# A change to a kernel

A Trainium2 kernel in Tile. Each change is traced through the code before it is run; then its result is given, and at the end why.

## The inputs

From the reference program:

~~~python
D_MODEL = 1024
BATCH = 1
SEQ = 256
DEPTH = 2
DEC_BATCH = 1
DEC_SEQ = 1024
PAST_LEN = 256
GRID_W = 64
D_MIX = D_MODEL
HEAD_DIM = 64
ATT_W = D_MIX // 2
N_HEADS = ATT_W // HEAD_DIM
N_KV = 2
GQA_G = N_HEADS // N_KV
KV_W = N_KV * HEAD_DIM
Q_BLOCK = 128
ROPE_BASE = 10000.0
LRU_W = D_MIX // 4
LRU_BLOCKS = 4
LRU_BS = LRU_W // LRU_BLOCKS
LRU_C = 8.0
LRU_CONV = 4
HY_W = D_MIX // 4
HY_CONV = 3
HY_BANDS = 16
HY_FEAT = 2 * HY_BANDS + 1
HY_FILT_HID = 64
HY_DECAY_FAST = 0.3
HY_DECAY_SLOW = 1.5
HY_DECAY_TARGET = 1e-2
D_FF = -(-8 * D_MODEL // (3 * 256)) * 256
EPS = 1e-6
OFF_K = ATT_W
OFF_V = OFF_K + KV_W
OFF_LX = OFF_V + KV_W
OFF_LG = OFF_LX + LRU_W
OFF_HY = OFF_LG + LRU_W
D_IN = OFF_HY + 3 * HY_W
kernel_name = 'hybrid_dit_attn_rglru_hyena_step'
~~~

The reference program's inputs, by name, type and shape:

~~~text
x_prompt: float32 [1, 256, 1024]
x_sample: float32 [1, 1024, 1024]
cache_k: float32 [1, 2, 256, 2, 64]
cache_v: float32 [1, 2, 256, 2, 64]
state_lru: float32 [1, 2, 2, 256]
c: float32 [1, 1024]
c_ctx: float32 [1024]
w_mod: float32 [2, 1024, 6144]
b_mod: float32 [2, 6144]
norm1_w: float32 [2, 1024]
norm2_w: float32 [2, 1024]
w_in: float32 [2, 1024, 2048]
q_norm_w: float32 [2, 64]
k_norm_w: float32 [2, 64]
lru_conv_w: float32 [2, 4, 256]
lru_conv_b: float32 [2, 256]
lru_gate_w: float32 [2, 2, 2, 4, 64, 64]
lru_gate_b: float32 [2, 2, 2, 256]
lru_lambda: float32 [2, 2, 256]
hy_conv_w: float32 [2, 3, 768]
hy_filt_w1: float32 [2, 33, 64]
hy_filt_b1: float32 [2, 64]
hy_filt_w2: float32 [2, 64, 64]
hy_filt_b2: float32 [2, 64]
hy_filt_w3: float32 [2, 64, 1024]
hy_filt_b3: float32 [2, 1024]
hy_skip: float32 [2, 2, 256]
w_out: float32 [2, 1024, 1024]
ffn_w1: float32 [2, 1024, 2816]
ffn_w3: float32 [2, 1024, 2816]
ffn_w2: float32 [2, 2816, 1024]
~~~

## The kernel

This version passes the check below. Parts that the changes do not touch are left out, as marked.

~~~python
import math
from contextlib import ExitStack, contextmanager
import numpy as np
import concourse.bass as bass
import concourse.tile as tile
from concourse import mybir
from concourse._compat import with_exitstack
F32 = mybir.dt.float32
F32R = mybir.dt.float32r
I32 = mybir.dt.int32
AF = mybir.ActivationFunctionType
ALU = mybir.AluOpType
AX = mybir.AxisListType
PSUM = bass.MemoryType.PSUM
DRAM = bass.MemoryType.DRAM
D = 1024
DEPTH = 2
SEQ = 256
LAT = 1024
PAST = 256
D_IN = 2048
D_FF = 2816
NFF = D_FF // 128
EPS = 1e-6
WBUFS, SBUFS = 4, 3
TCARGS = {"schedule_with_timeline_sim": True}
FT = 3
QT, SB = 3, 5
HOLD = 3
KPIECES = (4, 6, 0, 2)
KORDER = (4, 5, 6, 7, 0, 1, 2, 3)
PE, QX = 4, 2
MORDER = (6, 8, 7, 9, 10, 11, 4, 0, 12, 5, 1, 13, 2, 14, 3, 15)
PROWS = {}
def _rows():
    r = 0
    for name, n in (
        ("norm1_w", 8), ("norm2_w", 8), ("b_mod", 48), ("q_norm_w", 1), ("k_norm_w", 1),
        ("lru_conv_w", 8), ("lru_conv_b", 2), ("lru_gate_b", 8), ("lru_lambda", 4),
        ("hy_conv_w", 18), ("hy_skip", 4), ("state_lru", 4), ("hy_filt_b1", 1), ("hy_filt_b2", 1),
    ):
        PROWS[name] = r
        r += n
    return r
NROWS = _rows()
class Stream:
    pass
class Net:
    def __init__(self, ctx, tc, a):
        self.ctx, self.tc, self.nc, self.a = ctx, tc, tc.nc, a
    def pool(self, name, bufs=1, side=None, space=None, stack=None):
        kw = {}
        if side:
            kw["side"] = side
        if space is not None:
            kw["space"] = space
        return (stack or self.ctx).enter_context(self.tc.tile_pool(name=name, bufs=bufs, **kw))
    def setup(self):
        nc, a = self.nc, self.a
        self.gp = self.pool("glob", side="right")
        self.dp = self.pool("dram", space=DRAM)
        self.wp = self.pool("wts", side="right")
        self.psc = self.pool("psc", bufs=2, space=PSUM)
        g = self.gp
        self.ident = g.tile([128, 128], F32, name="ident")
        nc.sync.dma_start(self.ident, a["c_ident"])
        self.ones2 = g.tile([128, 4], F32, name="ones2")
        nc.sync.dma_start(self.ones2, a["c_ones"])
        self.lat, self.ctxs = Stream(), Stream()
        for s, n, t in ((self.lat, "l", LAT), (self.ctxs, "c", SEQ)):
            s.n, s.T, s.lat = n, t, n == "l"
            s.N = min(512, t)
            s.blks = [(i, s.N) for i in range(0, t, s.N)]
            s.h, s.x = {}, {}
            s.cond = 0 if s.lat else 1
            s.xd = [self.dp.tile([128, 8, s.N], F32, name=f"xd_{n}{i}") for i in range(len(s.blks))]
            s.pT = [self.dp.tile([D_IN, t], F32, name=f"pT_{n}{l}") for l in range(DEPTH)]
            nk = t + (PAST if n == "l" else 0)
            s.nk = nk
            s.qd = [self.dp.tile([8, 128, t], F32, name=f"qd_{n}{l}") for l in range(DEPTH)]
            s.kd = [self.dp.tile([128, 4, nk], F32, name=f"kd_{n}{l}") for l in range(DEPTH)]
            s.vd = [self.dp.tile([nk, 128], F32, name=f"vd_{n}{l}") for l in range(DEPTH)]
            s.fe = [self.dp.tile([2, t // 128, 128, 512], F32, name=f"fe_{n}{l}") for l in range(DEPTH)]
            s.mix = [self.dp.tile([D, t], F32, name=f"mix_{n}{l}") for l in range(DEPTH)]
            s.kf = [
                [self.dp.tile([s.T // 256, 128, 2, 512], F32, name=f"kf_{n}{l}{o}") for o in range(2)]
                for l in range(DEPTH)
            ]
        self.all = [(s, bi, b0, N) for s in (self.lat, self.ctxs) for bi, (b0, N) in enumerate(s.blks)]
        self.cols = [g.tile([128, NROWS], F32, name=f"cols{l}") for l in range(DEPTH)]
        self.modc = [g.tile([128, 2, 48], F32, name=f"modc{l}") for l in range(DEPTH)]
        self.nA = [[g.tile([128, 2, 8], F32, name=f"nA{l}_{j}") for j in range(2)] for l in range(DEPTH)]
    @contextmanager
    def psum(self, **tags):
        self.ltags = tags
        with self.tc.tile_pool(name="psl", bufs=1, space=PSUM) as self.psl:
            yield
    def ps_l(self, name, shape=(128, 512), tag="l"):
        if tag not in self.ltags:
            tag = "l"
        return self.psl.tile(list(shape), F32, tag=tag, name=name, bufs=self.ltags[tag])
    def ps_c(self, name, shape=(128, 512)):
        return self.psc.tile(list(shape), F32, tag="c", name=name)
    def ps(self, s, name, shape=(128, 512), tag="l"):
        return self.ps_l(name, shape, tag) if s.lat else self.ps_c(name, shape)
    def mm3(self, ps, wh, wl, xh, xl, first, last):
        mm = self.nc.tensor.matmul
        mm(ps, wh, xh, start=first, stop=False)
        mm(ps, wh, xl, start=False, stop=False)
        mm(ps, wl, xh, start=False, stop=last)
    def split(self, src, hi, lo, eng=None):
        nc = self.nc
        nc.scalar.activation(hi, src, AF.Copy)
        (eng or nc.vector).tensor_tensor(lo, src, hi.bitcast(F32), ALU.subtract)
    def rsqrt(self, pool, v, n, tag):
        nc = self.nc
        shp = [128, n]
        i1 = pool.tile(shp, I32, tag=tag + "i", name=tag + "i", bufs=2)
        nc.vector.tensor_scalar(i1, v.bitcast(I32), 1, None, ALU.logical_shift_right)
        i2 = pool.tile(shp, I32, tag=tag + "j", name=tag + "j", bufs=2)
        nc.vector.tensor_scalar(i2, i1, -1.0, float(0x5F3759DF), ALU.mult, ALU.add)
        r = i2.bitcast(F32)
        for k in range(4):
            t = pool.tile(shp, F32, tag=tag + "t", name=tag + "t", bufs=2)
            nc.vector.tensor_tensor(t, r, r, ALU.mult)
            nc.vector.scalar_tensor_tensor(t, t, -0.5, v, ALU.mult, ALU.mult)
            r2 = pool.tile(shp, F32, tag=f"{tag}r{k % 2}", name=f"{tag}r{k % 2}", bufs=2)
            nc.vector.scalar_tensor_tensor(r2, t, 1.5, r, ALU.add, ALU.mult)
            r = r2
        return r
    def params(self, pool):
        nc, a = self.nc, self.a
        for l in range(DEPTH):
            rows = pool.tile([128, 128], F32, tag="prow", name="prow")
            nc.vector.memset(rows, 0.0)
            def put(name, ap):
                r = PROWS[name]
                nc.sync.dma_start(rows[r:r + ap.shape[0], :ap.shape[1]], ap)
            for name in ("norm1_w", "norm2_w", "b_mod"):
                put(name, a[name][l].rearrange("(r p) -> r p", p=128))
            for name in ("q_norm_w", "k_norm_w", "hy_filt_b1", "hy_filt_b2"):
                put(name, a[name][l:l + 1, :])
            for name in ("q_norm_w", "k_norm_w"):
                r = PROWS[name]
                nc.sync.dma_start(rows[r:r + 1, 64:128], a[name][l:l + 1, :])
            put("lru_conv_w", a["lru_conv_w"][l].rearrange("k (r p) -> (k r) p", p=128))
            put("lru_conv_b", a["lru_conv_b"][l].rearrange("(r p) -> r p", p=128))
            put("lru_gate_b", a["lru_gate_b"][l].rearrange("d g (r p) -> (d g r) p", p=128))
            put("lru_lambda", a["lru_lambda"][l].rearrange("d (r p) -> (d r) p", p=128))
            put("hy_conv_w", a["hy_conv_w"][l].rearrange("k (r p) -> (k r) p", p=128))
            put("hy_skip", a["hy_skip"][l].rearrange("o (r p) -> (o r) p", p=128))
            put("state_lru", a["state_lru"][0, l].rearrange("d (r p) -> (d r) p", p=128))
            ps = self.ps_c("pp", (128, 128))
            nc.tensor.transpose(ps, rows, self.ident)
            nc.vector.tensor_copy(self.cols[l], ps[:, :NROWS])
    def col(self, l, name, i=0, n=1):
        r = PROWS[name] + i
        return self.cols[l][:, r:r + n]
    def conds(self, pool):
        nc, a = self.nc, self.a
        cr = pool.tile([16, 128], F32, name="cr")
        nc.sync.dma_start(cr[0:8], a["c"][0].rearrange("(r p) -> r p", p=128))
        nc.sync.dma_start(cr[8:16], a["c_ctx"].rearrange("(r p) -> r p", p=128))
        ps = self.ps_c("cps", (128, 16))
        nc.tensor.transpose(ps, cr, self.ident[:16, :16])
        cc = pool.tile([128, 16], F32, name="cc")
        nc.vector.tensor_copy(cc, ps)
        th = pool.tile([128, 16], F32, name="cth")
        nc.scalar.activation(th, cc, AF.Tanh, scale=0.5)
        sc = pool.tile([128, 16], F32, name="csc")
        nc.vector.scalar_tensor_tensor(sc, th, 1.0, cc, ALU.add, ALU.mult)
        nc.vector.tensor_scalar(sc, sc, 0.5, None, ALU.mult)
        self.cst = self.gp.tile([128, 8, 4], F32R, name="cst")
        sv = sc.rearrange("p (c k) -> p k c", k=8)
        nc.vector.tensor_copy(self.cst[:, :, 0:2], sv)
        nc.vector.tensor_tensor(self.cst[:, :, 2:4], sv, self.cst[:, :, 0:2].bitcast(F32), ALU.subtract)
        self.md = [self.dp.tile([4, 6144], F32, name=f"md{l}") for l in range(DEPTH)]
    def mods(self, l, n, new, psf, eng=None):
        nc, a = self.nc, self.a
        ps = psf("mps")
        for kk in range(4):
            src = a["w_mod"][l][kk * 256:(kk + 1) * 256, n * 512:(n + 1) * 512].rearrange("(k p) n -> p k n", p=128)
            w = self.wtile(src, (2, 512), eng or (nc.vector if kk % 2 else nc.gpsimd))
            for h in range(2):
                for k in range(2):
                    nc.tensor.matmul(ps[:4], self.cst[:, 2 * kk + k], w[:, h, k],
                                     start=(kk == 0 and h == 0 and k == 0), stop=(kk == 3 and h == 1 and k == 1))
        row = new([4, 512])
        nc.scalar.activation(row, ps[:4], AF.Copy)
        nc.sync.dma_start(self.md[l][:, n * 512:(n + 1) * 512], row)
        if n == 3:
            self.mods_fin(l, 0, 16, new, psf)
        elif n == 11:
            self.mods_fin(l, 16, 48, new, psf)
    def mods_fin(self, l, r0, r1, new, psf):
        nc = self.nc
        n = r1 - r0
        mh = new([2 * n, 2, 128])
        for c in range(2):
            nc.sync.dma_start(mh[c * n:(c + 1) * n],
                              self.md[l].rearrange("(h c) (r p) -> c r h p", c=2, p=128)[c, r0:r1])
        ms = new([2 * n, 128])
        nc.vector.tensor_tensor(ms, mh[:, 0], mh[:, 1], ALU.add)
        ps = psf("mtp", (128, 2 * n))
        nc.tensor.transpose(ps, ms, self.ident[:2 * n, :2 * n])
        for c in range(2):
            nc.vector.tensor_tensor(self.modc[l][:, c, r0:r1], ps[:, c * n:(c + 1) * n],
                                    self.col(l, "b_mod", r0, n), ALU.add)
            for j, nm in ((0, "norm1_w"), (1, "norm2_w")):
                o = 8 + 24 * j
                if r0 <= o < r1:
                    nc.vector.scalar_tensor_tensor(
                        self.nA[l][j][:, c], self.modc[l][:, c, o:o + 8], 1.0, self.col(l, nm, 0, 8),
                        ALU.add, ALU.mult)
    def mod(self, l, s, i, m):
        return self.modc[l][:, s.cond, i * 8 + m:i * 8 + m + 1]
    def x_new(self, s, bi, xp, bufs=1):
        s.x[bi] = xp.tile([128, 8, s.N], F32, tag="x_" + s.n, name="x_" + s.n, bufs=bufs)
    def load_x(self, s, src, pool, xp, bi):
        nc = self.nc
        self.x_new(s, bi, xp)
        for t in range(bi * s.N // 128, (bi + 1) * s.N // 128):
            o = t * 128 % s.N
            xr = self.wp.tile([128, D], F32, tag="wst", name="xr", bufs=SBUFS)
            nc.sync.dma_start(xr, src[0, t * 128:(t + 1) * 128, :])
            for h in range(2):
                ps = self.ps(s, "xps")
                for j in range(4):
                    d = h * 4 + j
                    nc.tensor.transpose(ps[:, j * 128:(j + 1) * 128], xr[:, d * 128:(d + 1) * 128], self.ident)
                nc.scalar.activation(
                    s.x[bi][:, h * 4:h * 4 + 4, o:o + 128],
                    ps.rearrange("p (d t) -> p d t", d=4), AF.Copy)
            if o + 128 == s.N:
                for d in range(8):
                    self.ss_add(s, pool, s.ss[bi], s.x[bi][:, d], d)
    def store_y(self, s, dst, pool, tag, bufs):
        nc = self.nc
        for t in range(s.T // 128):
            yr = pool.tile([128, D], F32, tag=tag, name="yr", bufs=bufs)
            for h in range(2):
                ps = self.ps(s, "yps")
                for j in range(4):
                    d = h * 4 + j
                    nc.tensor.transpose(ps[:, j * 128:(j + 1) * 128], s.x[t * 128 // s.N][:, d, t * 128 % s.N:t * 128 % s.N + 128], self.ident)
                nc.scalar.activation(yr[:, h * 512:(h + 1) * 512], ps, AF.Copy)
            nc.sync.dma_start(dst[0, t * 128:(t + 1) * 128, :], yr)
    def ss_new(self, s, pool):
        return [pool.tile([128, 2, N], F32, tag="ss" + s.n, name="ss", bufs=len(s.blks)) for _, N in s.blks]
    def ss_add(self, s, pool, ss, xs, d):
        nc = self.nc
        if d < 2:
            nc.scalar.activation(ss[:, d], xs, AF.Square)
        else:
            sq = pool.tile(list(xs.shape), F32, tag="ft", name="sq", bufs=FT)
            nc.scalar.activation(sq, xs, AF.Square)
            h = 0 if d % 3 == 0 else 1
            (nc.gpsimd if h else nc.vector).tensor_tensor(ss[:, h], ss[:, h], sq, ALU.add)
    def norm(self, s, l, j, bi, hp, tp):
        nc = self.nc
        b0, N = s.blks[bi]
        nt = N // 128
        ss, x = s.ss[bi], s.x[bi]
        hh = hp.tile([128, 8, N], F32R, tag="hh" + s.n, name="hh", bufs=2 * len(s.blks))
        hl = hp.tile([128, 8, N], F32R, tag="hh" + s.n, name="hl", bufs=2 * len(s.blks))
        p1 = self.ps(s, "nps1", (128, 2 * nt))
        for t in range(nt):
            for h in range(2):
                nc.tensor.matmul(p1[:, 2 * t:2 * t + 2], ss[:, h, t * 128:(t + 1) * 128], self.ones2[:, 0:2],
                                 start=h == 0, stop=h == 1)
        v = tp.tile([128, 2 * nt], F32, tag="nv", name="nv")
        nc.vector.tensor_scalar(v, p1, 1.0 / D, EPS, ALU.mult, ALU.add)
        r = self.rsqrt(tp, v, 2 * nt, "nr")
        p2 = self.ps(s, "nps2", (128, N))
        for t in range(nt):
            nc.tensor.matmul(p2[:, t * 128:(t + 1) * 128], r[:, 2 * t:2 * t + 1].to_broadcast([128, 128]),
                             self.ident, start=True, stop=True)
        for d in range(8):
            A, B = self.nA[l][j][:, s.cond, d:d + 1], self.mod(l, s, 3 * j, d)
            t = tp.tile([128, N], F32, tag="ft", name="nt", bufs=FT)
            nc.vector.scalar_tensor_tensor(t, x[:, d], A, p2, ALU.mult, ALU.mult)
            if d % 2 == 0:
                nc.scalar.activation(hh[:, d], t, AF.Identity, bias=B)
                nc.vector.scalar_tensor_tensor(hl[:, d], t, B, hh[:, d].bitcast(F32), ALU.add, ALU.subtract)
            else:
                nc.scalar.activation(t, t, AF.Identity, bias=B)
                self.split(t, hh[:, d], hl[:, d], nc.gpsimd)
        s.h[bi] = (hh, hl)
    def wtile(self, src, shp=(8, 128), eng=None):
        nc = self.nc
        st = self.wp.tile([128, *shp], F32, tag="wst", name="wst", bufs=SBUFS)
        nc.sync.dma_start(st, src)
        w = self.wp.tile([128, 2, *shp], F32R, tag="whl", name="whl", bufs=WBUFS)
        self.split(st, w[:, 0], w[:, 1], eng or nc.gpsimd)
        return w
    def w_in(self, l, pool):
        nc = self.nc
        self.cache_prep(self.lat, l, pool)
        self.rope = {}
        for b0, N in self.lat.blks:
            self.rope[b0] = pool.tile([128, 2, N], F32, tag="cs", name="cs", bufs=2)
            nc.sync.dma_start(self.rope[b0], self.a["c_rope"][:, :, b0:b0 + N])
        for m in MORDER:
            w = self.wtile(self.a["w_in"][l][:, m * 128:(m + 1) * 128].rearrange("(k p) m -> p k m", p=128))
            es = []
            for b in self.all:
# ... lines 307 to 311 left out
                e = pool.tile([128, N], F32, tag="pe", name="pe", bufs=PE)
# ... lines 313 to 322 left out
    def w_out(self, l, hp, tp):
        nc = self.nc
        h = {}
        for s, bi, b0, N in self.all:
            hh = hp.tile([128, 8, N], F32R, tag="hh" + s.n, name="mh", bufs=2 * len(s.blks))
            hl = hp.tile([128, 8, N], F32R, tag="hh" + s.n, name="ml", bufs=2 * len(s.blks))
            mv = s.mix[l].rearrange("(k p) t -> p k t", p=128)
            for k0 in KPIECES:
                st = tp.tile([128, 2, N], F32, tag="gl", name="mst", bufs=3)
# ... lines 332 to 334 left out
        def one(m, w, s, bi, b0, N):
            hh, hl = h[s, bi]
            ps = self.ps(s, "ops", (128, N))
            for i, k in enumerate(KORDER):
                self.mm3(ps, w[:, 0, k], w[:, 1, k], hh[:, k], hl[:, k], i == 0, i == 7)
            xs = s.x[bi][:, m]
            nc.vector.scalar_tensor_tensor(xs, ps, self.mod(l, s, 2, m), xs, ALU.mult, ALU.add)
            self.ss_add(s, tp, s.ss[bi], xs, m)
        def wt(m):
            return self.wtile(self.a["w_out"][l][:, m * 128:(m + 1) * 128].rearrange("(k p) m -> p k m", p=128))
        for m in range(8 - HOLD):
            w = wt(m)
# ... lines 347 to 353 left out
    def ffn(self, l, hp, pool, last, mods):
        nc, a = self.nc, self.a
        for c in range(NFF):
# ... lines 357 to 361 left out
            def up(s, bi, b0, N):
                hh, hl = s.h[bi]
                gb = pool.tile([128, 2, N], F32R, tag="g" + s.n, name="g", bufs=3 if s.lat else 1)
# ... lines 365 to 367 left out
                else:
                    pb = self.ps(s, "puv", (128, 2, 256))
                    pu, pv = pb[:, 0], pb[:, 1]
                for w, p in ((w1, pu), (w3, pv)):
                    for k in range(8):
                        self.mm3(p, w[:, 0, k], w[:, 1, k], hh[:, k], hl[:, k], k == 0, k == 7)
                t = pool.tile([128, N], F32, tag="ft", name="ft", bufs=FT)
# ... lines 375 to 382 left out
                    ps = self.ps(s, "py", (128, per, N))
# ... lines 384 to 397 left out
                    def nx(s, bi, b0, N):
                        self.norm(s, l + 1, 0, bi, hp, pool)
                        if s.lat:
                            nc.sync.dma_start(s.xd[bi], s.x[bi])
# ... lines 402 to 406 left out
    def head_norm(self, es, wc, pool):
# ... lines 408 to 411 left out
        for (s, bi, b0, n), e in es:
            sq = pool.tile([128, n], F32, tag="qt", name="qsq", bufs=QT)
# ... lines 414 to 418 left out
        v = pool.tile([128, c], F32, tag="qv", name="qv", bufs=2)
# ... lines 420 to 422 left out
        for (s, bi, b0, n), e in es:
# ... lines 424 to 430 left out
            if s.lat:
                cs = self.rope[b0]
                sh = pool.tile([128, n], F32, tag="qt", name="qsh", bufs=QT)
# ... lines 434 to 437 left out
            outs.append((s, b0, n, e))
        return outs
    def q_post(self, l, mt, es, pool):
        nc = self.nc
        wc = pool.tile([128, 1], F32, tag="qw", name="qw", bufs=2)
        nc.vector.tensor_scalar(wc, self.col(l, "q_norm_w"), 0.125, None, ALU.mult)
        for s, b0, n, qn in self.head_norm(es, wc, pool):
            for hd in range(2):
                qx = pool.tile([128, n], F32R, tag="qx", name="qx", bufs=QX)
                r = slice(64 * hd, 64 * hd + 64)
                o = slice(64 - 64 * hd, 128 - 64 * hd)
                nc.scalar.activation(qx[r], qn[r], AF.Copy)
                nc.vector.tensor_tensor(qx[o], qn[r], qx[r].bitcast(F32), ALU.subtract)
                nc.sync.dma_start(s.qd[l][2 * mt + hd, :, b0:b0 + n], qx.bitcast(F32))
    def k_store(self, s, l, kn, c0, n, pool):
        nc = self.nc
        for kv in range(2):
            r = slice(64 * kv, 64 * kv + 64)
            o = slice(64 - 64 * kv, 128 - 64 * kv)
            kh = pool.tile([128, n], F32R, tag="qx", name="kh", bufs=QX)
            kl = pool.tile([128, n], F32R, tag="qx", name="kl", bufs=QX)
# ... lines 459 to 464 left out
    def k_post(self, l, es, pool):
        nc, a = self.nc, self.a
        for s, b0, n, kn in self.head_norm(es, self.col(l, "k_norm_w"), pool):
            self.k_store(s, l, kn, b0 + s.nk - s.T, n, pool)
            if not s.lat:
                ps = self.ps(s, "kps", (128, 256))
                for t in range(2):
                    nc.tensor.transpose(ps[:, t * 128:(t + 1) * 128], kn[:, t * 128:(t + 1) * 128], self.ident)
                ko = pool.tile([128, 256], F32, tag="qt", name="ko", bufs=QT)
                nc.scalar.activation(ko, ps, AF.Copy)
                nc.sync.dma_start(a["new_k"][0, l].rearrange("(t p) h d -> p t (h d)", p=128),
                                  ko.rearrange("p (t c) -> p t c", t=2))
    def v_post(self, s, l, e, b0, n, pool):
        nc, a = self.nc, self.a
        nt = n // 128
        ps = self.ps(s, "vps", (128, nt, 128), "q")
        for t in range(nt):
            nc.tensor.transpose(ps[:, t], e[:, t * 128:(t + 1) * 128], self.ident)
        vt = pool.tile([128, nt, 128], F32, tag="qt", name="vt", bufs=QT)
        nc.scalar.activation(vt, ps, AF.Copy)
        r0 = b0 + s.nk - s.T
        nc.sync.dma_start(s.vd[l][r0:r0 + n].rearrange("(t p) c -> p t c", p=128), vt)
        if not s.lat:
            nc.sync.dma_start(a["new_v"][0, l].rearrange("(t p) h d -> p t (h d)", p=128), vt)
    def cache_prep(self, s, l, pool):
        nc, a = self.nc, self.a
        ck = pool.tile([128, 2, 128], F32, tag="qt", name="ck", bufs=QT)
        nc.sync.dma_start(ck, a["cache_k"][0, l].rearrange("(t p) h d -> p t (h d)", p=128))
        ps = self.ps(s, "ckp", (128, 256), "q")
        for t in range(2):
            nc.tensor.transpose(ps[:, t * 128:(t + 1) * 128], ck[:, t], self.ident)
        cks = pool.tile([128, 256], F32, tag="qt", name="cks", bufs=QT)
        nc.scalar.activation(cks, ps, AF.Copy)
        self.k_store(s, l, cks, 0, PAST, pool)
    def attention(self, s, l, pool):
        nc, a = self.nc, self.a
        NK = s.nk
# ... lines 502 to 504 left out
        for kv in range(2):
            kt = pool.tile([128, 2, NK], F32R, name=f"kt{kv}" + s.n)
            nc.sync.dma_start(kt.bitcast(F32), s.kd[l][:, 2 * kv:2 * kv + 2])
            vx = pool.tile([128, nkt, 128], F32, name=f"vx{kv}" + s.n)
# ... lines 509 to 516 left out
        U = 256
        for mt in range(4):
            kv = mt // 2
            for b0, n in s.blks:
                qs = []
                for hd in range(2):
                    qx = pool.tile([128, n], F32R, tag="qx", name="qx", bufs=3 if s.lat else 4)
                    nc.sync.dma_start(qx.bitcast(F32), s.qd[l][2 * mt + hd, :, b0:b0 + n])
                    qs.append(qx)
                for q0 in range(0, n, U):
                    po = self.attn_pair(s, pool, kts[kv], vxs[kv], qs, q0, U) if not s.lat else []
                    for hd in range(2 if s.lat else 0):
                        sb = pool.tile([128, nkt, U], F32, tag="sb", name="sb", bufs=SB)
# ... lines 530 to 537 left out
                        mx = pool.tile([128, U], F32, tag="mx", name="mx", bufs=2)
                        nc.vector.tensor_reduce(mx, sb.rearrange("p t q -> p q t"), AX.X, ALU.max)
                        ma = pool.tile([128, U], F32, tag="ma", name="ma", bufs=2)
# ... lines 541 to 549 left out
                    lt = pool.tile([128, U], F32, tag="lt", name="lt", bufs=2)
                    ot = pool.tile([128, U], F32, tag="ot", name="ot", bufs=2)
# ... lines 552 to 558 left out
    def attn_pair(self, s, pool, kt, vx, qs, q0, U):
        nc = self.nc
        sb = pool.tile([128, 2, 2, U], F32, tag="sb", name="sb", bufs=1)
# ... lines 562 to 568 left out
        mx = pool.tile([128, 2, U], F32, tag="mx", name="mx", bufs=2)
        nc.vector.tensor_reduce(mx, sb.rearrange("p h t q -> p h q t"), AX.X, ALU.max)
        ma = pool.tile([128, 2, U], F32, tag="ma", name="ma", bufs=2)
# ... lines 572 to 576 left out
        for hd in range(2):
# ... lines 578 to 580 left out
            po.append(o)
        return po
    def dwconv(self, out, xp, wcols, T, bias=None):
        nc = self.nc
        if bias is None:
            nc.vector.tensor_scalar(out, xp[:, 0:T], wcols[0], None, ALU.mult)
        else:
            nc.vector.tensor_scalar(out, xp[:, 0:T], wcols[0], bias, ALU.mult, ALU.add)
        for k in range(1, len(wcols)):
            nc.vector.scalar_tensor_tensor(out, xp[:, k:k + T], wcols[k], out, ALU.mult, ALU.add)
    def lru_consts(self):
        nc, a = self.nc, self.a
        self.sp2 = []
        for l in range(DEPTH):
            lam = self.col(l, "lru_lambda", 0, 4)
            t = {k: self.gp.tile([128, 4], F32, tag="sp" + k, name="sp" + k) for k in "abcdefg"}
# ... lines 597 to 608 left out
            sp = self.gp.tile([128, 3, 4], F32, name=f"sp2_{l}")
# ... lines 610 to 614 left out
        for l in range(DEPTH):
            gb = self.gp.tile([128, 8], F32, name=f"gb5_{l}")
            nc.vector.tensor_scalar(gb, self.col(l, "lru_gate_b", 0, 8), 0.5, None, ALU.mult)
            self.gb5.append(gb)
    def lru(self, s, l, pool):
        nc, a = self.nc, self.a
        T = s.T
        for ct in range(2):
            gw = pool.tile([128, 2, 2, 128], F32, tag="gw", name="gw")
# ... lines 624 to 628 left out
            xp = pool.tile([128, T + 3], F32, tag="xp", name="xp", bufs=1)
# ... lines 630 to 632 left out
            xc = pool.tile([128, T], F32, tag="xc", name="xc", bufs=1)
# ... lines 634 to 636 left out
            for d in range(2):
                su, u, r4, gx = (pool.tile([128, T], F32, tag="l" + c, name="l" + c) for c in "abcd")
# ... lines 639 to 658 left out
                h = pool.tile([128, T], F32, tag="lb" if d else "lh", name="lh")
# ... lines 660 to 668 left out
            gl = pool.tile([128, T], F32, tag="la", name="gl")
# ... lines 670 to 679 left out
    def sin(self, pool, dst, ps, bias, n, tag):
        nc = self.nc
        C1, C2 = 6.28125, 2 * math.pi - 6.28125
        M = 12582912.0
        x = pool.tile([64, n], F32, tag=tag + "x", name=tag + "x")
        nc.vector.tensor_scalar(x, ps, bias, None, ALU.add)
        k = pool.tile([64, n], F32, tag=tag + "k", name=tag + "k")
# ... lines 687 to 692 left out
    def filt_taps(self, s, l, pool, tag):
        nc, a = self.nc, self.a
        T, N = s.T, s.N
        nt = T // 128
        z = pool.tile([33, T], F32, tag="h2", name="z")
        nc.sync.dma_start(z, a["c_z" + s.n])
        w1 = pool.tile([33, 64], F32, tag="fw1", name="fw1")
        nc.sync.dma_start(w1, a["hy_filt_w1"][l])
        w2 = pool.tile([64, 64], F32, tag="fw2", name="fw2")
        nc.sync.dma_start(w2, a["hy_filt_w2"][l])
        w3 = pool.tile([65, 1024], F32, tag="fw3", name="fw3")
        nc.sync.dma_start(w3[0:64], a["hy_filt_w3"][l])
        nc.sync.dma_start(w3[64:65], a["hy_filt_b3"][l:l + 1, :])
        h1 = pool.tile([64, T], F32, tag="h1", name="h1")
# ... lines 707 to 710 left out
        h2 = pool.tile([65, T], F32, tag="h2", name="h2")
# ... lines 712 to 716 left out
        for t in range(nt):
            dec = pool.tile([128, 256], F32, tag="dec", name="dec", bufs=2)
            nc.sync.dma_start(dec, a["c_dec" + s.n][t])
            b2 = pool.tile([128, 2, 256], F32, tag="b2", name="b2", bufs=2)
            e2 = pool.tile([128, 2, 2, 256], F32, tag="e2", name="e2", bufs=2)
# ... lines 722 to 728 left out
                nc.vector.tensor_tensor(e2[:, 0, o], ps[:, 0], b2[:, o], ALU.add)
                nc.vector.tensor_tensor(e2[:, 1, o], ps[:, 0], b2[:, o], ALU.subtract)
            ev = e2.rearrange("p a o c -> p (a o) c")
            nc.gpsimd.tensor_tensor(ev, ev, dec.unsqueeze(1).to_broadcast([128, 4, 256]), ALU.mult)
            nc.sync.dma_start(s.fe[l].rearrange("c t p n -> t p c n")[t], e2.rearrange("p a o c -> p a (o c)"))
    def filt_spec(self, s, pool):
        nc, a = self.nc, self.a
        nt = s.T // 128
        nh = max(1, nt // 2)
        nm = s.T // 256
        dt = F32R if s.lat else F32
        nhl = 2 if s.lat else 1
        for c in range(2):
            eos = {}
            for l in range(DEPTH):
                for par in range(2):
                    eo = pool.tile([128, nhl, nh, 512], dt, tag="eo" + s.n, name="eo", bufs=5)
                    for i in range(nh):
                        if s.lat:
                            st = pool.tile([128, 512], F32, tag="eos", name="eos", bufs=2)
                            nc.sync.dma_start(st, s.fe[l][c, par * nh + i])
                            self.split(st, eo[:, 0, i], eo[:, 1, i])
                        else:
                            nc.sync.dma_start(eo[:, 0, i], s.fe[l][c, par * nh + i])
                    eos[l, par] = eo
            for m in range(nm):
                fc = pool.tile([128, nhl, nt, 128], dt, tag="fc" + s.n, name="fc", bufs=2)
                (nc.gpsimd if s.lat else nc.sync).dma_start(fc.rearrange("p b c d -> p (b c d)"), a["c_fc" + s.n][m, c])
                for l in range(DEPTH):
                    pss = []
                    for par in range(2):
                        eo = eos[l, par]
                        ps = self.ps_l("fp4")
                        for i in range(nh):
                            t = par * nh + i
                            if s.lat:
                                self.mm3(ps, fc[:, 0, t], fc[:, 1, t], eo[:, 0, i], eo[:, 1, i], i == 0, i == nh - 1)
                            else:
                                nc.tensor.matmul(ps, fc[:, 0, t], eo[:, 0, i], start=i == 0, stop=i == nh - 1)
                        pss.append(ps)
                    od = pool.tile([128, 512], F32, tag="od", name="od", bufs=1)
                    nc.scalar.activation(od, pss[1], AF.Copy)
                    kt = pool.tile([128, 2, 512], F32, tag="ktl", name="ktl", bufs=1)
                    pe = pss[0].rearrange("p (o c) -> p o c", o=2)
                    ov = od.rearrange("p (o c) -> p o c", o=2)
                    nc.vector.tensor_tensor(kt[:, :, 0:256], pe, ov, ALU.add)
                    nc.vector.tensor_tensor(kt[:, :, 256:512], pe, ov, ALU.subtract)
                    for o in range(2):
                        nc.sync.dma_start(s.kf[l][o][m, :, c], kt[:, o])
    def long_conv(self, s, l, o, v, pa, pb, pc, fin):
        nc, a = self.nc, self.a
        T, H = s.T, s.T // 2
        r = s.lat
        dt = F32R if r else F32
        nhl = 2 if r else 1
        nt = max(1, H // 128)
        nm = T // 256
        tp = min(2, nt)
        X = pb.tile([128, nhl, nt, 2, 2, 128], dt, tag="X", name="X")
        Q = H // 2
        for ct in range(2):
            pm = pa.tile([128, 2, H], F32, tag="pm", name="pm", bufs=2)
            vt = v[ct]
            ev, er = vt[:, 0:H:2], vt[:, T - 1:H:-2]
            od, orr = vt[:, 1:H:2], vt[:, T - 2:H - 1:-2]
            nc.gpsimd.tensor_tensor(pm[:, 0, 0:Q], ev, er, ALU.add)
            nc.gpsimd.tensor_tensor(pm[:, 0, Q:H], od, orr, ALU.add)
            nc.vector.tensor_tensor(pm[:, 1, 0:Q], ev, er, ALU.subtract)
            nc.vector.tensor_tensor(pm[:, 1, Q:H], orr, od, ALU.subtract)
            for t0 in range(0, nt, tp):
                ps = self.ps(s, "xps", (128, tp, 2, 128))
                for t in range(tp):
                    for c in range(2):
                        nc.tensor.transpose(ps[:, t, c], pm[:, c, (t0 + t) * 128:(t0 + t + 1) * 128], self.ident)
                nc.scalar.activation(X[:, 0, t0:t0 + tp, :, ct], ps, AF.Copy)
                if r:
                    nc.vector.tensor_tensor(X[:, 1, t0:t0 + tp, :, ct], ps, X[:, 0, t0:t0 + tp, :, ct].bitcast(F32),
                                            ALU.subtract)
        Xf = X.rearrange("p h t c k j -> p h t (c k j)")
        DE = [pc.tile([128, nhl, nm, 512], dt, tag=f"DE{c}", name=f"DE{c}") for c in range(2)]
        for m in range(nm):
            kt = pb.tile([128, 2, 512], F32, tag="kt", name="kt")
            nc.sync.dma_start(kt, s.kf[l][o][m])
            fw = pc.tile([128, 2, nhl, nt, 128], dt, tag="cst", name="fw", bufs=4 if r else 2)
            (nc.gpsimd if r else nc.sync).dma_start(fw.rearrange("p a b c d -> p (a b c d)"), a["c_fw" + s.n][m])
            ab = []
            for c in range(2):
                ps = self.ps(s, "abps")
                for t in range(nt):
                    if r:
                        self.mm3(ps, fw[:, c, 0, t], fw[:, c, 1, t], Xf[:, 0, t], Xf[:, 1, t], t == 0, t == nt - 1)
                    else:
                        nc.tensor.matmul(ps, fw[:, c, 0, t], Xf[:, 0, t], start=t == 0, stop=t == nt - 1)
                ab.append(ps)
            A = ab[0].rearrange("p (h c) -> p h c", h=2)
            B = ab[1].rearrange("p (h c) -> p h c", h=2)[:, ::-1, :]
            Kc = kt[:, 0].rearrange("p (h c) -> p h c", h=2)
            Ks = kt[:, 1].rearrange("p (h c) -> p h c", h=2)
            for c, ops in enumerate((((A, Kc), (B, Ks)), ((B, Kc), (A, Ks)))):
                tt = [pb.tile([128, 2, 256], F32, tag=f"cm{i * (i + c)}", name="cm") for i in range(2)]
                for i, (x, y) in enumerate(ops):
                    nc.vector.tensor_tensor(tt[i], x, y, ALU.mult)
                if c == 0:
                    nc.gpsimd.tensor_tensor(tt[0], tt[0], tt[1], ALU.add)
                else:
                    nc.vector.tensor_tensor(tt[0], tt[0], tt[1], ALU.subtract)
                src = tt[0].rearrange("p h c -> p (h c)")
                if r:
                    self.split(src, DE[c][:, 0, m], DE[c][:, 1, m], nc.gpsimd if c else nc.vector)
                else:
                    nc.scalar.activation(DE[c][:, 0, m], src, AF.Copy)
        De, Ee = (0, 0), (1, 0)
        Do, Eo = (0, 256), (1, 256)
        terms = (((De, 0), (Eo, 1)), ((Ee, 1), (Do, 0)))
        ivs = []
        for m in range(nm):
            iv = pc.tile([128, 2, nhl, H], dt, tag="cst", name="iv", bufs=4 if r else 2)
            (nc.gpsimd if r else nc.sync).dma_start(iv.rearrange("p a b c -> p (a b c)"), a["c_iv" + s.n][m])
            ivs.append(iv)
        for ct in range(2):
            pp = [self.ps(s, "ivps", (128, H)) for _ in range(2)]
            for m in range(nm):
                for i in (1, 0):
                    for j, ((c, o0), w) in enumerate(terms[i]):
                        cs = slice(o0 + ct * 128, o0 + ct * 128 + 128)
                        first, last = m == 0 and j == 0, m == nm - 1 and j == 1
                        if r:
                            self.mm3(pp[i], DE[c][:, 0, m, cs], DE[c][:, 1, m, cs], ivs[m][:, w, 0], ivs[m][:, w, 1],
                                     first, last)
                        else:
                            nc.tensor.matmul(pp[i], DE[c][:, 0, m, cs], ivs[m][:, w, 0], start=first, stop=last)
            ms = pa.tile([128, H], F32, tag="ms", name="ms")
            nc.scalar.activation(ms, pp[1], AF.Copy)
            y = pa.tile([128, T], F32, tag="pm", name="y", bufs=2)
            P = pp[0]
            nc.vector.tensor_tensor(y[:, 0:H:2], P[:, 0:Q], ms[:, 0:Q], ALU.add)
            nc.vector.tensor_tensor(y[:, T - 2:H - 1:-2], P[:, Q:H], ms[:, Q:H], ALU.add)
            nc.vector.tensor_tensor(y[:, T - 1:H:-2], P[:, 0:Q], ms[:, 0:Q], ALU.subtract)
            nc.vector.tensor_tensor(y[:, 1:H:2], P[:, Q:H], ms[:, Q:H], ALU.subtract)
            nc.vector.scalar_tensor_tensor(y, v[ct], self.col(l, "hy_skip", 2 * o + ct), y, ALU.mult, ALU.add)
            fin(ct, y)
    def hyena_pre(self, s, l, pool, vp):
        conv = self.hy_conv(s, l, pool)
        s.hv = [conv(0, ct, "hv", vp) for ct in range(2)]
    def hy_conv(self, s, l, pool):
        nc = self.nc
        T = s.T
        def conv(j, ct, tag, op):
            i = 2 * j + ct
            xp = pool.tile([128, T + 2], F32, tag="hxp", name="hxp")
            nc.vector.memset(xp[:, 0:1], 0.0)
            nc.vector.memset(xp[:, T + 1:T + 2], 0.0)
            nc.sync.dma_start(xp[:, 1:T + 1], s.pT[l][1280 + i * 128:1408 + i * 128, :])
            out = op.tile([128, T], F32, tag=tag, name=tag, bufs=2)
            self.dwconv(out, xp, [self.col(l, "hy_conv_w", 6 * k + i) for k in range(3)], T)
            return out
        return conv
    def hyena(self, s, l, pa, pb, pc):
        nc = self.nc
        v, conv = s.hv, self.hy_conv(s, l, pb)
        x1 = [conv(1, ct, "hx", pa) for ct in range(2)]
        def fin1(ct, y):
            nc.vector.tensor_tensor(v[ct], x1[ct], y, ALU.mult)
        self.long_conv(s, l, 0, v, pa, pb, pc, fin1)
        x2 = [conv(2, ct, "hx", pa) for ct in range(2)]
        def fin2(ct, y):
            nc.vector.tensor_tensor(y, y, x2[ct], ALU.mult)
            nc.sync.dma_start(s.mix[l][768 + ct * 128:896 + ct * 128, :], y)
        self.long_conv(s, l, 1, v, pa, pb, pc, fin2)
def scoped(net, name, side):
    return net.tc.tile_pool(name=name, bufs=1, side=side)
@with_exitstack
def hybrid_kernel(ctx: ExitStack, tc: tile.TileContext, a: dict):
    net = Net(ctx, tc, a)
    net.setup()
    nc = tc.nc
    lat, cs = net.lat, net.ctxs
    gp = net.gp
    cs.ss = net.ss_new(cs, gp)
    def rows(shp):
        return gp.tile(shp, F32, tag="mr", name="mrow", bufs=2)
    net.rows = rows
    todo = [(0, n) for n in range(4, 12)] + [(1, n) for n in range(12)]
    def some_mods(n, tag, eng=None):
        for _ in range(min(n, len(todo))):
            net.mods(*todo.pop(0), rows, lambda nm, shp=(128, 512): net.ps_l(nm, shp, tag), eng)
    def taps(k):
        for s in (lat, cs):
            net.filt_taps(s, k, pf, "q")
    def front0(hp):
        with scoped(net, "lt0", "left") as tp, scoped(net, "lx0", "left") as xp:
            lat.ss = net.ss_new(lat, tp)
            net.load_x(cs, a["x_prompt"], tp, gp, 0)
            net.load_x(lat, a["x_sample"], tp, xp, 0)
            for n in range(4):
                net.mods(0, n, rows, net.ps_c)
            net.norm(lat, 0, 0, 0, hp, tp)
            nc.sync.dma_start(lat.xd[0], lat.x[0])
            net.norm(cs, 0, 0, 0, hp, tp)
            net.load_x(lat, a["x_sample"], tp, xp, 1)
            net.norm(lat, 0, 0, 1, hp, tp)
            nc.sync.dma_start(lat.xd[1], lat.x[1])
            for k in range(DEPTH):
                taps(k)
    def front(l, hp):
        with scoped(net, f"lt{l}", "left") as tp, scoped(net, f"lx{l}", "left") as xp, net.psum(l=6):
            lat.ss = net.ss_new(lat, tp)
            for bi in range(2):
                net.x_new(lat, bi, xp, 2)
                nc.sync.dma_start(lat.x[bi], lat.xd[bi])
            net.w_out(l - 1, hp, tp)
            net.ffn(l - 1, hp, tp, l == DEPTH, list(todo))
            todo.clear()
            if l == DEPTH:
                net.store_y(lat, a["y_sample"], tp, "gl", 3)
                net.store_y(cs, a["y_prompt"], tp, "gl", 3)
    def lru_lat(l):
        with scoped(net, f"ll{l}", "right") as p, tc.high_priority(offset=6000 if l else 0):
            net.lru(lat, l, p)
    def pre(l, hvp):
        with scoped(net, f"hq{l}", "right") as p, tc.high_priority(offset=6000 if l else 0):
            net.hyena_pre(lat, l, p, hvp)
    def ctx_mix(l):
        with scoped(net, f"cm{l}", "right") as p:
            net.attention(cs, l, p)
        with scoped(net, f"cl{l}", "right") as p:
            net.lru(cs, l, p)
        with scoped(net, f"ch{l}", "right") as p:
            net.hyena_pre(cs, l, p, p)
            net.hyena(cs, l, p, p, p)
    def lat_mix(l):
        with scoped(net, f"ya{l}", "left") as pa:
            with scoped(net, f"yb{l}", "left") as pb, scoped(net, f"yc{l}", "left") as pc, net.psum(l=5, m=1):
                net.hyena(lat, l, pa, pb, pc)
                some_mods(8, "m")
            with scoped(net, f"la{l}", "left") as p, net.psum(s=3, o=2, m=1):
                net.attention(lat, l, p)
                some_mods(8, "m", nc.vector)
    with scoped(net, "pro", "right") as p:
        net.params(p)
        net.conds(p)
        net.lru_consts()
    for l in range(DEPTH):
        with scoped(net, f"hp{l}", "left") as hp:
            if l:
                front(l, hp)
            with net.psum(l=3, q=2, r=1):
                if l == 0:
                    flt = ExitStack()
                    pf = flt.enter_context(scoped(net, "flt", "right"))
                    front0(hp)
                with scoped(net, f"wi{l}", "left") as p:
                    net.w_in(l, p)
                if l == 0:
                    flt.close()
                hvs = scoped(net, f"hv{l}", "right")
                hvp = hvs.__enter__()
                if l:
                    lru_lat(l)
                    pre(l, hvp)
        if l == 0:
            for s in (cs, lat):
                with net.psum(l=5, r=1), scoped(net, "fs" + s.n, "left") as p:
                    net.filt_spec(s, p)
                    if s.lat:
                        pre(0, hvp)
                        lru_lat(0)
        lat_mix(l)
        ctx_mix(l)
        hvs.__exit__(None, None, None)
    with scoped(net, f"hp{DEPTH}", "left") as hp:
        front(DEPTH, hp)
def _r12(x):
    m, e = np.frexp(x.astype(np.float64))
    return np.ldexp(np.rint(m * 4096.0) / 4096.0, e).astype(np.float32)
def _hl(x):
    x32 = x.astype(np.float32)
    hi = _r12(x32)
    lo = _r12((x - hi.astype(np.float64)).astype(np.float32))
    return np.stack([hi, lo])
def _consts():
    c = {"c_ident": np.eye(128, dtype=np.float32)}
    on = np.ones((128, 4), np.float32)
# ... lines 1012 to 1026 left out
    for n, L in (("l", LAT), ("c", SEQ)):
        f32 = np.float32
        H = L // 2
# ... lines 1030 to 1042 left out
        tb = np.stack([np.cos(ph), np.sin(ph)])
        tt = np.concatenate([np.arange(0, H, 2), np.arange(1, H, 2)])
        th = np.pi * (((2 * tt + 1)[:, None] * (2 * f + 1)[None, :]) % (8 * L)) / (4 * L)
        w1 = np.cos(th) + np.sin(th)
        w2 = np.cos(th) - np.sin(th)
# ... lines 1048 to 1059 left out
        c["c_iv" + n] = np.ascontiguousarray(x).reshape(nm, 128, -1)
    return c
_INS = ['x_prompt', 'x_sample', 'cache_k', 'cache_v', 'state_lru', 'c', 'c_ctx', 'w_mod', 'b_mod', 'norm1_w',
        'norm2_w', 'w_in', 'q_norm_w', 'k_norm_w', 'lru_conv_w', 'lru_conv_b', 'lru_gate_w', 'lru_gate_b',
        'lru_lambda', 'hy_conv_w', 'hy_filt_w1', 'hy_filt_b1', 'hy_filt_w2', 'hy_filt_b2', 'hy_filt_w3',
        'hy_filt_b3', 'hy_skip', 'w_out', 'ffn_w1', 'ffn_w3', 'ffn_w2']
_OUTS = [('y_prompt', (1, SEQ, D)), ('y_sample', (1, LAT, D)), ('new_k', (1, DEPTH, SEQ, 2, 64)),
         ('new_v', (1, DEPTH, SEQ, 2, 64)), ('new_state_lru', (1, DEPTH, 2, 256))]
def kernel(**inputs):
# ... lines 1069 to 1074 left out
    for name, v in given.items():
        arrays[f"in_{name}_dram"] = v
        args[name] = nc.dram_tensor(f"in_{name}_dram", v.shape, mybir.dt.from_np(v.dtype), kind="ExternalInput").ap()
    for name, shape in _OUTS:
        args[name] = nc.dram_tensor(f"out_{name}_dram", shape, F32, kind="ExternalOutput").ap()
    with tile.TileContext(nc, **TCARGS) as tc:
        hybrid_kernel(tc, args)
    r = _run(nc, [arrays], core_ids=[0])
    return tuple(r.results[0][f"out_{name}_dram"] for name, _ in _OUTS)
~~~

## The check

Each version is built for the chip and then run in the instruction-level simulator with its race detector on. The run must end, and the outputs must be finite and agree with the reference within bounds. A version can fail by a data race, a semaphore race, a deadlock, NaN or inf, wrong values, a read of memory that it has not written, or a refusal by the build. The simulator fills memory that was never written with NaN and refuses most reads of bytes that still belong to an earlier tile. Tile gives a tile its slot at its first write; tiles of one tag take their slots in the order in which the code first writes them, while other ready work may be reordered; a deadlock over slots is found when the kernel is built.

## Change 1, to the kernel above

~~~diff
--- before.py
+++ after.py
@@ -30,7 +30,7 @@
 KPIECES = (4, 6, 0, 2)
 KORDER = (4, 5, 6, 7, 0, 1, 2, 3)
 PE, QX = 4, 2
-MORDER = (6, 8, 7, 9, 10, 11, 4, 0, 12, 5, 1, 13, 2, 14, 3, 15)
+MORDER = (6, 8, 7, 9, 10, 11, 4, 0, 5, 1, 12, 2, 3, 13, 14, 15)
 PROWS = {}
 def _rows():
     r = 0
@@ -825,7 +825,7 @@
             Kc = kt[:, 0].rearrange("p (h c) -> p h c", h=2)
             Ks = kt[:, 1].rearrange("p (h c) -> p h c", h=2)
             for c, ops in enumerate((((A, Kc), (B, Ks)), ((B, Kc), (A, Ks)))):
-                tt = [pb.tile([128, 2, 256], F32, tag=f"cm{i * (i + c)}", name="cm") for i in range(2)]
+                tt = [pb.tile([128, 2, 256], F32, tag=f"cm{i + 2 * c}", name="cm") for i in range(2)]
                 for i, (x, y) in enumerate(ops):
                     nc.vector.tensor_tensor(tt[i], x, y, ALU.mult)
                 if c == 0:
@@ -906,7 +906,7 @@
     gp = net.gp
     cs.ss = net.ss_new(cs, gp)
     def rows(shp):
-        return gp.tile(shp, F32, tag="mr", name="mrow", bufs=2)
+        return gp.tile(shp, F32, tag="mr", name="mrow", bufs=1)
     net.rows = rows
     todo = [(0, n) for n in range(4, 12)] + [(1, n) for n in range(12)]
     def some_mods(n, tag, eng=None):
~~~

### Trace

1. Hunks in order.
   - Hunk 1 changes the constant `MORDER`. It sets the order in which `w_in` takes the 16 column blocks, and so the order of first writes of tags `wst`, `whl`, `pe`, `qt`, `qx`.
   - Hunk 2 changes the tag of the two products in `long_conv` from `cm{i * (i + c)}` to `cm{i + 2 * c}`, in pool `pb`, shape [128, 2, 256] F32.
   - Hunk 3 changes tag `mr` in pool `glob` from `bufs=2` to `bufs=1`. `rows` is handed as `new` to `mods`, and through it to `mods_fin`.

2. Hunk 1, coverage. The new tuple is 6, 8, 7, 9, 10, 11, 4, 0, 5, 1, 12, 2, 3, 13, 14, 15. Sorted, it is 0 to 15 with no repeat, and `D_IN` / 128 = 2048 / 128 = 16, so every block of `w_in` is still computed once.

3. Hunk 1, slots. Could two q blocks in a row (2, 3) exhaust `pe`? One block makes three `e` tiles (two of the latent stream, one of the context) against `PE` = 4. The next block's tiles need slots that the previous block's readers give up, and those readers are earlier in the code. The old order already ran two head-normalised blocks back to back (4, then 0). The dispatch lines in `w_in` and the body of `head_norm` are left out, so any deferral in them cannot be checked. The printed lines show no fault here.

4. Hunk 2, tags by hand. Before: c=0 gave cm0, cm1; c=1 gave cm0, cm2. After: c=0 gives cm0, cm1; c=1 gives cm2, cm3. For each c, `nc.vector.tensor_tensor(tt[i], x, y, ALU.mult)` writes both tiles before they are combined into `tt[0]`, and `src` reads `tt[0]` afterwards. The two tiles of each list have different tags, so no tile waits on its partner. On the next `m`, cm0 waits for the c=0 `split` or `activation`, which is earlier code. Operands keep their shapes and engines: the vector multiplies each read one PSUM and one SBUF tensor, and GpSimd touches only SBUF.

5. Hunk 2, space. The new tag cm3 costs 2 × 256 × 4 = 2048 bytes per partition in `pb`. Hunk 3 frees one `mr` slot, whose largest tile is [4, 512] F32 = 2048 bytes, in `glob`, which is live throughout. The sum is unchanged while `pb` is open, for the latent and the context stream alike, and lower elsewhere.

6. Hunk 3, `mods` itself. `row = new([4, 512])` is written by `nc.scalar.activation(row, ps[:4], AF.Copy)` and read by the DMA into `self.md[l]`. With one slot the next `row` waits for that DMA. The DMA depends on nothing later, so for n = 0, 1, 2 the chain only runs serially.

7. Hunk 3, `mods_fin`, first reached from `front0`: `for n in range(4): net.mods(0, n, rows, net.ps_c)`. At n = 3 it is called with r0=0, r1=16, n=16.
   - `mh = new([2 * n, 2, 128])` is [32, 2, 128], tag `mr`. Its first write is the DMA for c=0, which takes the only slot once `row` of n=3 has been stored.
   - `ms = new([2 * n, 128])` is [32, 128], also tag `mr`, because `rows` gives every shape the same tag.
   - `nc.vector.tensor_tensor(ms, mh[:, 0], mh[:, 1], ALU.add)` is the first write of `ms` and the only read of `mh`.

8. Can that add obtain a slot? `ms` needs the one `mr` slot before the add can run. The slot belongs to `mh` until every accessor of `mh` is done, and the add is itself an accessor. The add therefore waits for its own completion. Before the change `ms` took the second slot and the cycle did not exist. The tag is private to `rows`, and no other `mr` tile's release can help.

9. Could reordering of other ready work avoid this? No: one instruction holds both sides of the wait, so no schedule orders the release before the slot request. The path is unconditional at l=0, n=3, and it recurs at n=11 and for layer 1.

10. Weighing. Hunks 1 and 2 show no fault in the printed lines, and the space trade balances. Hunk 3 leaves source and destination of one vector add needing separate `mr` tiles with a single slot, certain on every schedule. Slots are assigned while the kernel is built, so the forecast is a slot deadlock reported at build, before any simulation, at the first `mods_fin` call.

Verdict before the run: it deadlocks (chance of passing: 2 in 100).

### Result

The version deadlocked.

~~~text
DeadlockException: Deadlock detected!
Tile x_l_722 (needed by I-730, InstActivation from kernel.py::231) is waiting for a slot of tag 'x_l' (without tag= or offset=, a tile's tag is its name) of pool 'lx0' (bufs=1); all of that tag's slots are held by x_l_323.
Tile wst_1418 (needed by I-1419, InstDMACopy from kernel.py::292) is waiting for a slot of tag 'wst' (without tag= or offset=, a tile's tag is its name) of pool 'wts' (bufs=3); all of that tag's slots are held by xr_737, xr_751, xr_765.
Tile xps_739 (needed by I-740, InstMatmult from kernel.py::230) is waiting for a slot of tag 'l' of pool 'psl' (bufs=3); all of that tag's slots are held by nps2_608, xps_725, xps_731.
Tile mrow_563 (needed by I-564, InstTensorTensor from kernel.py::203) is waiting for a slot of tag 'mr' of pool 'glob' (bufs=1); all of that tag's slots are held by mrow_560.
Tile hxp_4176 (needed by I-4177, InstMemset from kernel.py::879) is waiting for a slot of tag 'hxp' (without tag= or offset=, a tile's tag is its name) of pool 'hq0' (bufs=1); all of that tag's slots are held by hxp_4168.
If the tiles on a line above must be live at the same time, raise bufs= for their tag or give some of them another tag.
  line 1080, in kernel: with tile.TileContext(nc, **TCARGS) as tc:
~~~

## Trying a fix

Step 8 found this fault: `mrow_563`, needed by the add I-564 at line 203, wants tag `mr` (bufs=1), held by `mrow_560`, which is `mh`. A repair can give the sum storage without a second slot; `mh[:, 0]`, dead after the add, costs no bytes.

~~~diff
--- before.py
+++ after.py
@@ -200,5 +200,5 @@
             nc.sync.dma_start(mh[c * n:(c + 1) * n],
                               self.md[l].rearrange("(h c) (r p) -> c r h p", c=2, p=128)[c, r0:r1])
-        ms = new([2 * n, 128])
+        ms = mh[:, 0]
         nc.vector.tensor_tensor(ms, mh[:, 0], mh[:, 1], ALU.add)
         ps = psf("mtp", (128, 2 * n))
~~~

The add now writes over its own first input, element by element at equal addresses, and the transpose reads that half, so `mods_fin` holds one `mr` tile and `bufs=1` suffices. The next `row` waits only for the earlier transpose. No space is added: cm3's 2048 bytes stay paid for by the dropped `mr` slot. What remains is a second fault hidden until now, in the left-out dispatch of the new `MORDER` or in pool placement; neither seems likely. Chance of passing: 86 in 100.

The patched version passed the check.

The pass confirms that with the sum in `mh[:, 0]` the build no longer deadlocks; the run that passed was in the simulator, not on a chip. The patch cures the fault, and `mr` keeps its one slot. It gives up `mh`'s release at the add: the slot is now held through the transpose. "The next `row` waits only for the earlier transpose" fits a `row` after `mods_fin`; for its slot, a `row` after another `row` waits for the store into `self.md[l]`. Hunks 1 and 2 were not run alone.

## Why change 1 failed

Tile releases a tile's slot only after all accessors of that tile; the message confirms that `mrow_560` held the one slot for which the add waited. With `bufs=2` in the earlier kernel, `ms` took the second slot, which protected the add. The lines on `x_l`, `xps` and `wst` follow from this wait. `norm` of the first latent block needs the `nA` and `modc` columns that `mods_fin` writes after the add, so `x_l_323` and `nps2_608` keep their slots. The second latent block's `x_l_722` and `xps_739` wait behind them, and the `xr` tiles that hold `wst` wait with that block.

On a chip. The build stops while the instructions are being ordered, so no program exists and nothing reaches a chip.

The trace in hindsight. The forecast before the first run was right, and steps 7 and 8 decided it. Step 6 also holds, since the patched version keeps `bufs=1` for `row` and `mh`, which take the slot in turn.

Step 3 rested partly on left-out lines of `w_in` and `head_norm`. The patched version keeps the new `MORDER` and the cm tags, and it passed, so the check found no fault in either beside the other hunk. Step 5's balance carries over to the patched version, because the patch adds no tile.

To carry over. When a change lowers the `bufs` of a tag, look at each first write of a tile of that tag and at the tiles that hold the tag's slots at that point. If all of the tag's slots are held and every holder still has an accessor that is that write, or that waits for it, the build deadlocks. With a single slot, one instruction that reads one tile of the tag while making the first write of another is enough; an allocator such as `rows`, which gives every shape the same tag, makes this easy to miss.
